# A change to a kernel

A Trainium2 kernel in Tile. Each change is traced through the code before it is run; then its result is given, and at the end why.

## The inputs

From the reference program:

~~~python
D_MODEL = 2048
BATCH = 1
SEQ = 512
DEPTH = 1
DEC_BATCH = 8
DEC_SEQ = 1
PAST_LEN = 4096
PAGE_SIZE = 128
DN_HEADS = 8
DN_DK = 128
DN_DV = 128
DN_QK = DN_HEADS * DN_DK
DN_V = DN_HEADS * DN_DV
CONV_W = 4
CONV_CH = 2 * DN_QK + DN_V
CHUNK = 64
S5_CH = D_MODEL // 2
S5_GROUP = 16
S5_GROUPS = S5_CH // S5_GROUP
S5_STATE = 64
FFN_HIDDEN = -((-8 * D_MODEL) // (3 * 256)) * 256
IN_SIZES = (DN_QK, DN_QK, DN_V, DN_V, DN_HEADS, DN_HEADS, S5_CH, D_MODEL, D_MODEL)
IN_DIM = DN_QK + DN_QK + DN_V + DN_V + DN_HEADS + DN_HEADS + S5_CH + D_MODEL + D_MODEL
NORM_EPS = 1e-6
L2_EPS = 1e-6
kernel_name = "hybrid_gdn_s5_decoder_step"
_first_inputs = setup_inputs
_narrow_inputs = setup_inputs
~~~

The reference program's inputs, by name, type and shape:

~~~text
x_prompt: float32 [1, 512, 2048]
x_sample: float32 [8, 1, 2048]
state_dn_conv: float32 [1, 8, 3, 3072]
state_dn_ssm: float32 [1, 8, 8, 128, 128]
state_s5_re: float32 [1, 8, 64, 64]
state_s5_im: float32 [1, 8, 64, 64]
norm1: float32 [1, 2048]
w_in: float32 [1, 2048, 9232]
dn_conv_w: float32 [1, 4, 3072]
dn_a_log: float32 [1, 8]
dn_dt_bias: float32 [1, 8]
dn_norm_w: float32 [1, 128]
w_br_dn: float32 [1, 1024, 2048]
s5_lam_re: float32 [1, 64, 64]
s5_lam_im: float32 [1, 64, 64]
s5_log_dt: float32 [1, 64]
s5_b_re: float32 [1, 64, 64, 16]
s5_b_im: float32 [1, 64, 64, 16]
s5_c_re: float32 [1, 64, 16, 64]
s5_c_im: float32 [1, 64, 16, 64]
s5_d: float32 [1, 1024]
w_glu: float32 [1, 1024, 1024]
w_br_s5: float32 [1, 1024, 2048]
w_out: float32 [1, 2048, 2048]
norm2: float32 [1, 2048]
w_ffn_gate: float32 [1, 2048, 5632]
w_ffn_up: float32 [1, 2048, 5632]
w_ffn_down: float32 [1, 5632, 2048]
norm_f: float32 [2048]
~~~

## The kernel

This version passes the check below. Parts that the changes do not touch are left out, as marked.

~~~python
import math
from contextlib import ExitStack
import concourse.bass as bass
import concourse.tile as tile
from concourse import mybir
from concourse.masks import make_identity
from concourse._compat import with_exitstack
F32 = mybir.dt.float32
F32R = mybir.dt.float32r
AF = mybir.ActivationFunctionType
ALU = mybir.AluOpType
AX = mybir.AxisListType
PSUM = bass.MemoryType.PSUM
DRAM = bass.MemoryType.DRAM
P = 128
D = 2048
NTOK = 512
NB = 8
T = NTOK + NB
HF = T // 2
KD = D // P
FF = 5632
HEADS = 8
EPS = 1e-6
NEG = -150.0
HP = 400
C_Q, C_K, C_V, C_Z, C_BA, C_U, C_GD, C_GS = 0, 1024, 2048, 3072, 4096, 4112, 5136, 7184
# ... lines 28 to 37 left out
):
    nc = tc.nc
    V, G, A, PE = nc.vector, nc.gpsimd, nc.scalar, nc.tensor
    xp = x_prompt[0]
    xs = x_sample.rearrange("b l d -> (b l) d")
    w_in, w_br_dn, w_glu, w_br_s5, w_out = w_in[0], w_br_dn[0], w_glu[0], w_br_s5[0], w_out[0]
    w_ffn_gate, w_ffn_up, w_ffn_down = w_ffn_gate[0], w_ffn_up[0], w_ffn_down[0]
    cp = ctx.enter_context(tc.tile_pool(name="cp", bufs=1))
    wp = ctx.enter_context(tc.tile_pool(name="wp", bufs=2))
    dp = ctx.enter_context(tc.tile_pool(name="dp", bufs=1, space=DRAM))
    pm = ctx.enter_context(tc.tile_pool(name="pm", bufs=2, space=PSUM))
    ps_s, big_s, gp_s = (ctx.enter_context(ExitStack()) for _ in range(3))
    ps = ps_s.enter_context(tc.tile_pool(name="ps", bufs=2, space=PSUM))
    big = big_s.enter_context(tc.tile_pool(name="big", bufs=6))
    def slot(name):
        return big.tile([P, 8, T], F32R, tag="slot", name=name)
    def pmt(name="m", tag="m"):
        return pm.tile([P, 512], F32, tag=tag, name=name)
    def halves(ap):
        return ap.rearrange("p (a b) -> p a b", a=2)
    def lo_part(out, full, hi):
        V.tensor_tensor(out, full, hi.bitcast(F32), ALU.subtract)
    def weights(src, k0, nk, col):
        raw = wp.tile([P, 8, P], F32, tag="raw", name="raw", bufs=3)
        hi = wp.tile([P, 8, P], F32R, tag="whi", name="whi")
        lo = wp.tile([P, 8, P], F32R, tag="wlo", name="wlo")
        nc.sync.dma_start(
            raw[:, :nk], src[k0 * P:(k0 + nk) * P, col:col + P].rearrange("(k p) m -> p k m", p=P))
        A.activation(hi[:, :nk], raw[:, :nk], AF.Copy)
        lo_part(lo[:, :nk], raw[:, :nk], hi[:, :nk])
        return hi, lo
    def product(src, row0, col, xs_, name="pt"):
        pt = ps.tile([P, 2, 512], F32, tag="pt", name=name)
# ... lines 71 to 82 left out
    ident = cp.tile([P, P], F32, name="ident")
    make_identity(nc, ident)
    ones = cp.tile([P, P], F32, name="ones")
    G.memset(ones, 1.0)
    triu = cp.tile([P, P], F32, name="triu")
    G.affine_select(out=triu, in_=ones, pattern=[[1, P]], compare_op=ALU.is_ge, fill=0.0,
                    base=0, channel_multiplier=-1)
    mneg = cp.tile([P, 2, P], F32, name="mneg")
    G.memset(mneg, 0.0)
    G.affine_select(out=mneg[:, 0], in_=mneg[:, 0], pattern=[[1, P]], compare_op=ALU.is_gt,
                    fill=NEG, base=0, channel_multiplier=-1)
    G.affine_select(out=mneg[:, 1], in_=mneg[:, 1], pattern=[[1, P]], compare_op=ALU.is_ge,
                    fill=NEG, base=0, channel_multiplier=-1)
    neghalf = cp.tile([P, 16], F32, name="neghalf")
    G.memset(neghalf, -0.5)
    def rsqrt(t):
        n = t.shape[1]
        G.tensor_tensor(t, t, neghalf[0:t.shape[0], 0:n], ALU.pow)
    vecs = cp.tile([P, 2, P], F32, name="vecs")
# ... lines 102 to 107 left out
    def load_vectors():
        with tc.tile_pool(name="vr", bufs=1) as vr:
            rows = vr.tile([P, 2, P], F32, name="rows")
# ... lines 111 to 121 left out
    HT = []
# ... lines 123 to 126 left out
    with tc.tile_pool(name="x0", bufs=1) as x0:
        xt = [x0.tile([P, D], F32, name=f"x{c}") for c in range(5)]
        ss = x0.tile([P, 5, 2], F32, name="ss")
        junk = x0.tile([P, D // 2], F32, name="junk")
# ... lines 131 to 170 left out
        hd = x0.tile([P, KD, NB], F32, name="hd")
# ... lines 172 to 178 left out
    usc = [dp.tile([P, T], F32, name=f"usc{i}") for i in range(8)]
    ysc = [dp.tile([P, T], F32, name=f"ysc{i}") for i in range(8)]
    g5sc = [dp.tile([P, T], F32, name=f"g5sc{i}") for i in range(8)]
    gates = [[dp.tile([P, T], F32, name=f"gate{j}_{i}") for i in range(KD)] for j in range(2)]
    bb = cp.tile([P, 5, 8], F32, name="bb")
    gg = cp.tile([P, 5, 8], F32, name="gg")
    egc = cp.tile([P, 4, 8], F32, name="egc")
    negc = cp.tile([P, 4, 8], F32, name="negc")
    gcs = cp.tile([P, 4, 8], F32, name="gcs")
    egl = cp.tile([P, 4, 8], F32, name="egl")
    ekd = cp.tile([P, 4, 8], F32, name="ekd")
    decv = cp.tile([P, 2, 8, 8], F32, name="decv")
    def beta_decay():
        with tc.tile_pool(name="bap", bufs=1) as bp:
            bc = bp.tile([P, 2, 8], F32, name="bc")
# ... lines 194 to 197 left out
            bsb = bp.tile([16, T], F32, name="bsb")
# ... lines 199 to 203 left out
            tb = bp.tile([P, 5, 16], F32, name="tb")
# ... lines 205 to 208 left out
            xa = bp.tile([P, 5, 8], F32, name="xa")
            V.tensor_tensor(xa, tb[:, :, 8:16], bc[:, 1:2].to_broadcast([P, 5, 8]), ALU.add)
            e = bp.tile([P, 5, 8], F32, name="e")
            V.scalar_tensor_tensor(e, xa, -1.0, xa, op0=ALU.mult, op1=ALU.min)
            A.activation(e, e, AF.Exp)
            den = bp.tile([P, 5, 8], F32, name="den")
# ... lines 215 to 217 left out
            z2 = bp.tile([P, 5, 8], F32, name="z2")
            V.tensor_tensor(z2, e, e, ALU.mult)
            q = bp.tile([P, 5, 8], F32, name="q")
# ... lines 221 to 238 left out
            dv = bp.tile([8, 2, 8, 8], F32, name="dv")
            eg = bp.tile([8, 2, 8], F32, name="eg")
# ... lines 241 to 248 left out
    def s5_setup(pp, sp, s5m):
        rows = sp.tile([32, 3, P], F32, name="s5rows")
        dtc = sp.tile([32, 2], F32, name="dtc")
# ... lines 252 to 254 left out
        dk = sp.tile([32, 2], F32, name="dk")
        dq = sp.tile([32, 2], F32, name="dq")
        di = sp.tile([32, 2], mybir.dt.int32, name="di")
# ... lines 258 to 274 left out
        lam = sp.tile([P, 3, 32], F32, name="lam")
# ... lines 276 to 278 left out
        def tl(name):
            if name not in names:
                names[name] = sp.tile([P, 32], F32, name="s5" + name)
            return names[name]
        def tt(o, a, b, op):
            V.tensor_tensor(o, a, b, op)
            return o
        def ts(o, a, s1, op0, s2=None, op1=None):
            if s2 is None:
                V.tensor_scalar(o, a, s1, None, op0=op0)
            else:
                V.tensor_scalar(o, a, s1, s2, op0=op0, op1=op1)
            return o
        def stt(o, a, s, b, op0, op1):
            V.scalar_tensor_tensor(o, a, s, b, op0=op0, op1=op1)
            return o
        M, S, AD = ALU.mult, ALU.subtract, ALU.add
# ... lines 296 to 309 left out
        NA = 7
        def tla(name):
            return sp.tile([P, NA, 32], F32, tag="ang" + name, name="ang" + name)
# ... lines 313 to 333 left out
        t2, sn, cs = tla("kf"), tla("sn"), tla("cs")
# ... lines 335 to 342 left out
        sc = pp.tile([P, NA, 2, 32], F32, name="sc")
# ... lines 344 to 356 left out
        apow = pp.tile([P, 3, 2, 32], F32, name="apow")
        ai_n = pp.tile([P, 3, 32], F32, name="ai_n")
# ... lines 359 to 361 left out
        def square(ore, oim, re, im):
            tt(tmp, im, im, M)
            tt(oim, re, im, M)
            ts(oim, oim, 2.0, M)
            tt(ore, re, re, M)
            tt(ore, ore, tmp, S)
# ... lines 368 to 370 left out
        rho = pp.tile([P, 32], F32, name="rho")
# ... lines 372 to 390 left out
        bbar = pp.tile([P, 2, 32, 16], F32, name="bbar")
        cc = pp.tile([P, 2, 32, 16], F32, name="cc")
        braw = sp.tile([P, 2, 32, 16], F32, name="braw")
        t1 = sp.tile([P, 32, 16], F32, name="t1")
# ... lines 395 to 416 left out
    GB = 4
    NCK = NTOK // 8
    def cmul(eng, tp, out, inp, sre, sim, nim, n):
        t1 = tp.tile([P, 2, GB, 64], F32, tag="cma", name="cm1")[:, :, :, 0:n]
        t2 = tp.tile([P, 2, GB, 64], F32, tag="cmb", name="cm2")[:, :, :, 0:n]
        sh = [P, GB, n]
        eng.tensor_tensor(t1, inp, sre.unsqueeze(1).unsqueeze(3).to_broadcast([P, 2, GB, n]), ALU.mult)
        eng.tensor_tensor(t2[:, 0], inp[:, 1], nim.unsqueeze(2).to_broadcast(sh), ALU.mult)
        eng.tensor_tensor(t2[:, 1], inp[:, 0], sim.unsqueeze(2).to_broadcast(sh), ALU.mult)
        eng.tensor_tensor(out, t1, t2, ALU.add)
    def u_tile(i, upp):
        pt = product(w_in, 0, C_U + i * P, HT)
        us = gp.tile([P, T], F32, tag="gtile", name="us")
        A.activation(halves(us), pt[:, :, 0:HF], AF.Copy)
        up = upp[:, i]
        V.tensor_copy(up[:, 0:NTOK].rearrange("p (l n) -> p l n", l=8),
                      us[:, 0:NTOK].rearrange("p (n l) -> p l n", l=8))
        V.tensor_copy(up[:, NTOK:T], us[:, NTOK:T])
        nc.sync.dma_start(usc[i], up)
    def gate_tile(t):
        j, i = t // KD, t % KD
        pt = product(w_in, 0, (C_GD, C_GS)[j] + i * P, HT)
        gt = gp.tile([P, T], F32, tag="gate", name="gate")
        with tc.high_priority(offset=HP):
            A.activation(halves(gt), pt[:, :, 0:HF], AF.Sigmoid)
            nc.sync.dma_start(gates[j][i], gt)
    def s5_steps(upp):
        with ExitStack() as es:
            s5m = slot("s5m").bitcast(F32).rearrange("p a b -> p (a b)")
            sp = es.enter_context(tc.tile_pool(name="s5c", bufs=1))
            su_s = es.enter_context(ExitStack())
            su = su_s.enter_context(tc.tile_pool(name="s5u", bufs=1))
            apow, ai_n, rot, rho, bbar, cc = s5_setup(sp, su, s5m)
            x0 = sp.tile([P, 2, 2, 8, 16], F32, name="x0s")
            pfin = sp.tile([P, 2, 32], F32, name="pfin")
            sfin = sp.tile([P, 2, 2, 8, 16], F32, name="sfin")
            for i, src in enumerate((state_s5_re, state_s5_im)):
                xr = su.tile([P, 2, P], F32, name="xr", bufs=2)
# ... lines 455 to 462 left out
            s1 = es.enter_context(tc.tile_pool(name="s5w", bufs=1))
            s2 = es.enter_context(tc.tile_pool(name="s5x", bufs=2))
            tz = [s5m[:, j * 1024:(j + 1) * 1024].rearrange("p (g m) -> p g m", g=8) for j in range(2)]
            Q = s5m[:, 2048:3072].rearrange("p (r g l c) -> p r g l c", r=2, g=GB, l=8)
            uz = [s1.tile([P, 8, 80], F32, name=f"uz{j}") for j in range(2)]
            bd = s1.tile([P, 2, GB, 2, 16], F32, name="bd")
# ... lines 469 to 471 left out
            def tables(bt):
                gs = slice(bt * GB, (bt + 1) * GB)
                T_, U_ = tz[bt % 2], uz[bt % 2]
# ... lines 475 to 480 left out
                W = s1.tile([P, 2, GB, 9, 16], F32, name="W")
# ... lines 482 to 493 left out
                QT = s2.tile([P, GB, 2, P], F32, name="QT")
# ... lines 495 to 507 left out
                kd = s1.tile([32, GB, P], F32, name="kd")
# ... lines 509 to 514 left out
                E = s2.tile([P, 2, GB, NCK], F32, name="E")
                G.memset(E[:, 0, :, 0:1], 1.0)
                G.memset(E[:, 1, :, 0:1], 0.0)
                for i in range(6):
# ... lines 519 to 522 left out
                    t1 = s1.tile([P, 2, GB, 32], F32, name="et1")
                    t2 = s1.tile([P, 2, GB, 32], F32, name="et2")
# ... lines 525 to 529 left out
                WR = s2.tile([P, GB, 2, P], F32, name="WR")
# ... lines 531 to 535 left out
            def states(bt):
                gs = slice(bt * GB, (bt + 1) * GB)
                T_, U_ = tz[bt % 2], uz[bt % 2]
                QT, E = st[bt]["QT"], st[bt]["E"]
                rz = s1.tile([P, 2, GB, NCK], F32, name="rz")
# ... lines 541 to 544 left out
                bs = s1.tile([P, 2, GB, 72], F32, name="bs")
# ... lines 546 to 558 left out
                v1 = s1.tile([P, 2, GB, NCK], F32, name="v1")
                v2 = s1.tile([P, 2, GB, NCK], F32, name="v2")
# ... lines 561 to 575 left out
                X = s2.tile([P, GB, 2, 73], F32, name="X")
# ... lines 577 to 585 left out
                d1 = s1.tile([P, 2, GB, 8], F32, name="d1")
# ... lines 587 to 591 left out
            def outputs(bt):
                gs = slice(bt * GB, (bt + 1) * GB)
                T_, U_ = tz[bt % 2], uz[bt % 2]
                WR, X = st[bt]["WR"], st[bt]["X"]
                ys = s1.tile([P, 8, 72], F32, name="ys")
# ... lines 597 to 608 left out
            def finish(bt):
                yt = gp.tile([P, T], F32, tag="gtile", name="yt")
                nc.sync.dma_start(yt, ysc[bt])
                V.scalar_tensor_tensor(yt, upp[:, bt], dskip[:, bt:bt + 1], yt, op0=ALU.mult, op1=ALU.add)
                gt = gp.tile([P, T], F32, tag="gtile", name="gt")
                A.activation(gt[:, 0:NTOK].rearrange("p (n l) -> p l n", l=8),
                             yt[:, 0:NTOK].rearrange("p (l n) -> p l n", l=8), AF.Gelu_apprx_tanh)
                A.activation(gt[:, NTOK:T], yt[:, NTOK:T], AF.Gelu_apprx_tanh)
                nc.sync.dma_start(g5sc[bt], gt)
# ... lines 618 to 632 left out
            for r, (po, so) in enumerate(((p_s5_re, s_s5_re), (p_s5_im, s_s5_im))):
# ... lines 634 to 637 left out
                fs = gp.tile([P, T], F32, tag="gtile", name="fs")[:, 0:3 * P].rearrange("p (a m) -> p a m", a=3)
# ... lines 639 to 644 left out
    def decode(dec, dd, de, ohi, olo):
        q_, k_, v_, z_ = (dec[:, i].rearrange("p h b -> p (h b)") for i in range(4))
        def t64(name):
            return dd.tile([P, 64], F32, name=name)
        kqn = dd.tile([P, 2, 64], F32, name="kqn")
# ... lines 650 to 653 left out
        nr = dd.tile([P, 1], F32, name="nr")
# ... lines 655 to 663 left out
        for b in range(NB):
            st = de.tile([P, 8, P], F32, name="st", bufs=8)
# ... lines 666 to 678 left out
        be = decv[:, 1].rearrange("p h b -> p (h b)")
# ... lines 680 to 693 left out
        on = dd.tile([64, 1], F32, name="on")
# ... lines 695 to 704 left out
        vr = dd.tile([64, P], F32, name="vr")
        V.tensor_copy(vr, pvt[0:64, 0:P])
        vsc = dp.tile([8, 8, P], F32, name="vsc")
# ... lines 708 to 710 left out
        for b in range(NB):
            st = sts[b]
            vb = de.tile([P, 8, P], F32, name="vb")
# ... lines 714 to 719 left out
    def dn_steps(ohi, olo):
        with ExitStack() as es:
            d1 = es.enter_context(tc.tile_pool(name="d1", bufs=1))
            nc.sync.dma_start(s_dn_conv[0, :, 0:2, :], state_dn_conv[0, :, 1:3, :])
            hsum = d1.tile([P, 24, 8], F32, name="hsum")
            with tc.tile_pool(name="dh", bufs=1) as dh:
                hr = dh.tile([24, 3072], F32, name="hr")
                nc.sync.dma_start(hr, state_dn_conv[0].rearrange("b i c -> (b i) c"))
                ht = dh.tile([P, 24, 8, 3], F32, name="ht")
# ... lines 729 to 734 left out
                h2 = dh.tile([P, 24, 8], F32, name="h2")
# ... lines 736 to 740 left out
            u0 = d1.tile([P, 4, 32], F32, name="u0")
            with tc.tile_pool(name="dg", bufs=1) as dg:
                u0g = dg.tile([16, 32, 32], F32, name="u0g")
# ... lines 744 to 748 left out
            ub = [d1.tile([P, 4, P], F32, name=f"ub{j}") for j in range(2)]
            l64 = [d1.tile([64, 4, 64], F32, name=f"l64{j}") for j in range(2)]
            for t in ub + l64:
                G.memset(t, 0.0)
            xdsc = [dp.tile([4, 4, 32, 32], F32, name=f"xdsc{j}") for j in range(2)]
            uisc = [dp.tile([4, 4, 32, 32], F32, name=f"uisc{j}") for j in range(2)]
            dec = d1.tile([P, 4, 8, 8], F32, name="dec")
            d2s = es.enter_context(ExitStack())
            d2 = d2s.enter_context(tc.tile_pool(name="d2", bufs=2))
            hd = {}
            def conv_tile(h, s):
                c0, ti = ((C_K, 8), (C_Q, 0), (C_V, 16))[s]
                t = ti + h
                if s == 0:
                    hd[h] = dict(kq=d2.tile([P, 2, T], F32, name="kq", bufs=3), tail=d2.tile([P, 3, 11], F32, name="tail"))
                if s == 2:
                    hd[h]["vv"] = d2.tile([P, T], F32, name="vv", bufs=3)
                dst = hd[h]["vv"] if s == 2 else hd[h]["kq"][:, s]
                pt = product(w_in, 0, c0 + h * P, HT)
                pre = d2.tile([P, 3 + T], F32, name="pre")
                G.memset(pre[:, 0:3], 0.0)
                A.activation(halves(pre[:, 3:3 + T]), pt[:, :, 0:HF], AF.Copy)
                yc = d2.tile([P, T], F32, name="yc", bufs=1)
# ... lines 772 to 780 left out
            def z_tile(h):
                pt = product(w_in, 0, C_Z + h * P, HT)
                zs = d2.tile([P, T], F32, name="zs")
                A.activation(halves(zs), pt[:, :, 0:HF], AF.Silu)
                G.tensor_copy(dec[:, 3, h], zs[:, NTOK:T])
                hd[h]["zs"] = zs
            def conv_state(h):
                pcr = pmt("pcr", "e")
                for s in range(3):
                    PE.transpose(pcr[0:11, s * P:(s + 1) * P], hd[h]["tail"][:, s], ident)
                crow = gp.tile([P, T], F32, tag="gtile", name="crow")[0:11, 0:3 * P].rearrange("p (s c) -> p s c", s=3)
                V.tensor_copy(crow.rearrange("p s c -> p (s c)"), pcr[0:11, 0:384])
                for s, ti in enumerate((8, 0, 16)):
                    c = (ti + h) * P
                    nc.sync.dma_start(p_dn_conv[0, 0, :, c:c + P], crow[0:3, s])
                    nc.sync.dma_start(s_dn_conv[0, :, 2, c:c + P], crow[3:11, s])
            def prep(h):
                kq = hd[h]["kq"]
                sq = d2.tile([P, 2, NTOK], F32, tag="g4", name="sq")
# ... lines 800 to 805 left out
                sse = d2.tile([P, 8], F32, name="sse")
                V.tensor_scalar(sse, pss[:, 0:8], EPS, None, op0=ALU.add)
                rkq = d2.tile([P, 8], F32, name="rkq")
                V.tensor_copy(rkq, sse)
                rsqrt(rkq)
                irk = d2.tile([P, 4], F32, name="irk")
                V.tensor_tensor(irk, sse[:, 0:4], rkq[:, 0:4], ALU.mult)
                dj = d2.tile([P, 4], F32, name="dj")
                V.tensor_tensor(dj, rkq[:, 0:4], rkq[:, 0:4], ALU.mult)
                V.tensor_tensor(dj, dj, bb[:, 0:4, h], ALU.mult)
                kdc = d2.tile([P, 4], F32, name="kdc")
                V.tensor_tensor(kdc, dj, ekd[:, :, h], ALU.mult)
                gam = d2.tile([P, 4, 2, P], F32, tag="g4", name="gam")
# ... lines 819 to 825 left out
                xpm = d2.tile([P, 4, 2, P], F32, name="xpm")
# ... lines 827 to 834 left out
                xm = gp.tile([P, T], F32, tag="gtile", name="xm")[:, 0:NTOK].rearrange("p (c i) -> p c i", c=4)
# ... lines 836 to 840 left out
                dx = d2.tile([P, 32, 32], F32, tag="g4", name="dx")
                nc.sync.dma_start(dx.rearrange("p j i -> p (j i)"),
                                    xds.rearrange("c b j i -> (c b) (j i)").unsqueeze(0).to_broadcast([8, 16, 1024]))
                uu = d2.tile([P, 4, 32], F32, name="uu")
                G.tensor_copy(uu, u0)
                tm = d2.tile([P, 4, 32], F32, name="tm", bufs=1)
# ... lines 847 to 857 left out
            def invert(h):
# ... lines 859 to 864 left out
                uc = d2.tile([P, 4, 32], F32, name="uc", bufs=1)
# ... lines 866 to 868 left out
                lc = d2.tile([P, 4, 32], F32, name="lc", bufs=1)
# ... lines 870 to 873 left out
                zt = d2.tile([P, 4, 32], F32, name="zt", bufs=1)
# ... lines 875 to 893 left out
                zt2 = d2.tile([P, 4, 64], F32, name="zt2", bufs=1)
# ... lines 895 to 903 left out
                kdt = d2.tile([P, 4, P], F32, name="kdt", bufs=1)
                vt = d2.tile([P, 4, P], F32, name="vt", bufs=1)
# ... lines 906 to 914 left out
            def chunk(h, cs):
                kq = hd[h]["kq"]
                xpm = hd[h]["xpm"]
                U = hd[h]["U"]
                kdt = hd[h]["kdt"]
                vt = hd[h]["vt"]
                if cs[0] == 0:
                    hd[h]["ot"] = d2.tile([P, 4, P], F32, name="ot", bufs=1)
                    S = None
                else:
                    S = hd[h]["S"]
                ot = hd[h]["ot"]
                for c in cs:
                    tsl = slice(c * P, (c + 1) * P)
                    pa = pmt("pa")
                    if c:
                        PE.matmul(pa[:, 0:P], kq[:, 0, tsl], S, start=True, stop=True)
                        PE.matmul(pa[:, P:2 * P], kq[:, 1, tsl], S, start=True, stop=True)
                        r = d2.tile([P, P], F32, name="r")
                        V.scalar_tensor_tensor(r, pa[:, 0:P], negc[:, c, h:h + 1], vt[:, c],
                                               op0=ALU.mult, op1=ALU.add)
                        o1 = d2.tile([P, P], F32, name="o1")
# ... lines 937 to 941 left out
                    w = d2.tile([P, P], F32, name="w")
# ... lines 943 to 945 left out
                    Sn = d2.tile([P, P], F32, name="S")
# ... lines 947 to 952 left out
                    S = Sn
                hd[h]["S"] = S
            def output(h):
                S = hd[h]["S"]
# ... lines 957 to 960 left out
                oss = d2.tile([P, 4], F32, name="oss")
                osq = d2.tile([P, P], F32, name="osq")
                for c in range(4):
                    A.activation(osq, ot[:, c], AF.Square, accum_out=oss[:, c:c + 1])
                rq = d2.tile([P, 4], F32, name="rq")
# ... lines 966 to 975 left out
                of = gp.tile([P, T], F32, tag="gtile", name="of")[:, 0:NTOK]
# ... lines 977 to 999 left out
            with tc.tile_pool(name="dd", bufs=1) as dd, tc.tile_pool(name="de", bufs=2) as de, \
                    tc.tile_pool(name="dt", bufs=4) as dt:
                yield dt
                yield from decode(dec, dd, de, ohi, olo)
    gp = gp_s.enter_context(tc.tile_pool(name="gp", bufs=2))
# ... lines 1005 to 1018 left out
    for _ in s5:
# ... lines 1020 to 1031 left out
    OT = [(ohi[:, k], olo[:, k]) for k in range(8)]
# ... lines 1033 to 1035 left out
    for k in range(8):
        gf = gl.tile([P, T], F32, tag="gtile", name="gf")
# ... lines 1038 to 1041 left out
    for i in range(8):
        pt = product(w_glu, 0, i * P, G5)
        sg = gl.tile([P, T], F32, tag="gtile", name="sg")
        A.activation(halves(sg), pt[:, :, 0:HF], AF.Sigmoid)
        gf = gl.tile([P, T], F32, tag="gtile", name="gf")
# ... lines 1047 to 1051 left out
    GT = [(ghi[:, k], glo[:, k]) for k in range(8)]
    def s5_part(t, out, gl):
        gs = gl.tile([P, T], F32, tag="gtile", name="gs")
        nc.sync.dma_start(gs, gates[1][t])
        pt = product(w_br_s5, 0, t * P, GT)
        V.tensor_tensor(halves(out), pt[:, :, 0:HF], halves(gs), ALU.mult)
    m2 = slot("m2").bitcast(F32)
    for t in range(8):
        s5_part(t, m2[:, t], gl)
        next(dn, None)
    for _ in dn:
        pass
    gp_s.close()
    acc_ = [slot("acc0").bitcast(F32), slot("acc1").bitcast(F32)]
    def acc(t):
        return acc_[t // 8][:, t % 8]
    fin = big_s.enter_context(tc.tile_pool(name="fin", bufs=1))
    rstd2 = fin.tile([P, T], F32, name="rstd2")
    asc = [dp.tile([P, T], F32, name=f"asc{t}") for t in range(KD)]
    def squares(pool):
        ssq = pool.tile([P, T], F32, name="ssq", bufs=1)
        sqt = pool.tile([P, T], F32, name="sqt", bufs=1)
        def add(t, x):
            if t == 0:
                A.activation(ssq, x, AF.Square)
            else:
                A.activation(sqt, x, AF.Square)
                (V if t == KD - 1 else G).tensor_tensor(ssq, ssq, sqt, ALU.add)
        def rstd():
            pr = pmt("pr")
            for c in range(4):
                PE.matmul(pr[:, c:c + 1], ssq[:, c * P:(c + 1) * P], ones[:, 0:1], start=True, stop=True)
            PE.matmul(pr[0:NB, 4:5], ssq[:, NTOK:T], ones[:, 0:1], start=True, stop=True)
            rt = cp.tile([P, 5], F32, name="rt")
            G.memset(rt, 1.0)
            V.tensor_scalar(rt[:, 0:4], pr[:, 0:4], 1.0 / D, EPS, op0=ALU.mult, op1=ALU.add)
            V.tensor_scalar(rt[0:NB, 4:5], pr[0:NB, 4:5], 1.0 / D, EPS, op0=ALU.mult, op1=ALU.add)
            rsqrt(rt)
            return rt
        return add, rstd
    XS = {}
    NAMES = ("B11", "B21", "T2", "T1", "T3", "T4", "B22")
    XS["T3"] = fin.tile([P, 8, T], F32R, name="xt3")
    def parts(x, q):
        return x[:, q, 0:HF], x[:, q, HF:T]
    def put(name, q, src, scale=None):
        hi, lo = parts(XS[name], q)
        if scale is None:
            A.activation(hi, src, AF.Copy)
            lo_part(lo, src, hi)
        else:
            A.activation(hi, src, AF.Copy, scale=scale)
            V.scalar_tensor_tensor(lo, src, scale, hi.bitcast(F32), op0=ALU.mult, op1=ALU.subtract)
    with tc.tile_pool(name="xdp", bufs=1) as xdp:
        xdt = fin.tile([P, KD, NB], F32, name="xdt")
        xd = xdp.tile([NB, D], F32, name="xd")
# ... lines 1108 to 1112 left out
    with tc.tile_pool(name="mp", bufs=8) as mp, tc.tile_pool(name="mq", bufs=2) as mq:
        add_squares, rstd = squares(mq)
        for m in range(2):
            MT = []
            for i in range(8):
                t = m * 8 + i
                gd = mq.tile([P, T], F32, name="gd")
# ... lines 1120 to 1122 left out
                else:
                    gs = mq.tile([P, T], F32, name="gs")
# ... lines 1125 to 1128 left out
                mhi = mp.tile([P, T], F32R, name="mhi")
                mlo = mp.tile([P, T], F32R, name="mlo")
# ... lines 1131 to 1136 left out
            for t in range(KD):
                a = acc(t)
                if m == 0:
                    xt = mq.tile([P, 4, P], F32, name="xt")
# ... lines 1141 to 1153 left out
                if t < 8:
                    A.activation(a, a, AF.Copy, scale=sc)
                    put("B11", t, a[:, 0:HF])
                    t1 = mq.tile([P, HF], F32, name="t1", bufs=1)
                    G.tensor_tensor(t1, a[:, HF:T], a[:, 0:HF], ALU.subtract)
                    put("T1", t, t1)
                else:
                    q = t - 8
                    b = acc(q)
                    t3 = mq.tile([P, HF], F32, name="t3")
                    t2 = mq.tile([P, HF], F32, name="t2")
                    put("B21", q, a[:, 0:HF], sc)
                    V.scalar_tensor_tensor(t3, a[:, HF:T], sc, b[:, HF:T], op0=ALU.mult, op1=ALU.subtract)
                    G.tensor_tensor(t2, t3, b[:, 0:HF], ALU.add)
                    put("T2", q, t2)
                    put("T3", q, t3)
                    V.scalar_tensor_tensor(b[:, 0:HF], a[:, 0:HF], sc, t2, op0=ALU.mult, op1=ALU.subtract)
                    A.activation(b[:, HF:T], a[:, HF:T], AF.Copy, scale=sc)
        rt = rstd()
    ps_s.close()
    px_ = ctx.enter_context(tc.tile_pool(name="px", bufs=1, space=PSUM))
    def bank(tag, bufs=1):
        return px_.tile([P, 512], F32, tag=tag, name="p" + tag, bufs=bufs)[:, 0:HF]
    pair = []
    def split_tiles(kp):
        if pair:
            hi, lo = pair.pop()
            return hi[:, 4:4 + kp], lo[:, 4:4 + kp]
        hi = wp.tile([P, 8, P], F32R, tag="whi", name="whi")
        lo = wp.tile([P, 8, P], F32R, tag="wlo", name="wlo")
        if kp <= 4:
            pair.append((hi, lo))
        return hi[:, 0:kp], lo[:, 0:kp]
    def strassen(A_, kp, X, sp, rep):
        def comb(a, b, op):
            t = sp.tile([P, (kp + 3) // 4 * 4, P], F32, tag="s", name="s")[:, 0:kp]
            G.tensor_tensor(t, a, b, op)
            return t
        def prod(o, w, name, start=True):
            hi, lo = split_tiles(kp)
            A.activation(hi, w, AF.Copy)
            lo_part(lo, w, hi)
            for q in range(kp):
                xhi, xlo = X(name, q)
                for i, (w_, x_) in enumerate(((hi, xhi), (hi, xlo), (lo, xhi))):
                    PE.matmul(o, w_[:, q], x_, start=start and q == 0 and i == 0, stop=q == kp - 1 and i == 2,
                              skip_group_check=not start)
        x = bank("x", 2)
        prod(x, A_[0][0], "B11")
        rep("p1", x)
        yield
        z = bank("z")
        prod(z, A_[0][1], "B21")
        rep("11", z)
        s1 = comb(A_[1][0], A_[1][1], ALU.add)
        s2 = comb(s1, A_[0][0], ALU.subtract)
        prod(x, s2, "T2", start=False)
        rep("u2", x)
        y = bank("y")
        prod(y, s1, "T1")
        s4 = comb(A_[0][1], s2, ALU.subtract)
        s3 = comb(A_[0][0], A_[1][0], ALU.subtract)
        prod(x, s3, "T3", start=False)
        rep("u3", x)
        rep("22", y)
        yield
        prod(x, A_[1][1], "T4", start=False)
        rep("21", x)
        prod(y, s4, "B22", start=False)
        rep("12", y)
    def run(streams):
        last = None
        for g in streams:
            next(g)
            if last:
                next(last, None)
            next(g)
            last = g
        next(last, None)
    def block(src, k0, nk, col, pool):
        raw = pool.tile([P, 8, P], F32, tag="raw", name="raw", bufs=3 if pool is wp else None)
        nc.sync.dma_start(
            raw[:, 0:nk], src[k0 * P:(k0 + nk) * P, col:col + P].rearrange("(k p) m -> p k m", p=P))
        return raw
    NP = FF // (2 * P)
    hsc = [dp.tile([P, 4, HF], F32, name=f"hsc{i}") for i in range(NP)]
    r2 = halves(rstd2)
    with tc.tile_pool(name="rw", bufs=4) as rw, tc.tile_pool(name="sp", bufs=4) as sp, \
            tc.tile_pool(name="fp", bufs=2) as fp:
# ... lines 1243 to 1246 left out
        b22 = [fp.tile([P, 4, HF], F32, tag="hu", name="b22") for _ in range(2)]
        for j in range(2):
            A.activation(b22[j], acc_[0][:, 4 * j:4 * j + 4, HF:T], AF.Copy)
        XS["B22"] = slot("xB22")
        for q in range(8):
            put("B22", q, b22[q // 4][:, q % 4])
        sgate = [None]
        first = [True]
        def rstd_rows():
            prb = [pmt("prb0"), pmt("prb1")]
            for c in range(4):
                PE.matmul(prb[0][:, c * P:(c + 1) * P], rt[:, c:c + 1].to_broadcast([P, P]), ident, start=True, stop=True)
            PE.matmul(prb[1][:, 0:NB], rt[0:NB, 4:5].to_broadcast([NB, P]), ident[0:NB, 0:NB], start=True, stop=True)
            V.tensor_copy(rstd2[:, 0:NTOK], prb[0])
            V.tensor_copy(rstd2[:, NTOK:T], prb[1][:, 0:NB])
        def up_or_gate(i, up):
            src = w_ffn_up if up else w_ffn_gate
            A_ = [[block(src, 8 * j, 8, (2 * i + n) * P, rw if n else wp) for j in range(2)] for n in range(2)]
            c = fp.tile([P, 4, HF], F32, tag="hu" if up else "hg", name="hu" if up else "hg")
            tmp = {}
            def rep(step, o):
                if step in ("p1", "u2", "u3"):
                    tmp[step] = fp.tile([P, HF], F32, name=step, bufs=1)
                    A.activation(tmp[step], o, AF.Copy)
                    return
                j = (int(step[0]) - 1) * 2 + int(step[1]) - 1
                d = c[:, j]
                if step == "21":
                    if up:
                        V.tensor_tensor(d, o, sgate[0][:, j], ALU.mult)
                    else:
                        V.tensor_tensor(d, o, r2[:, 0], ALU.mult)
                    return
                V.tensor_tensor(d, o, tmp[{"11": "p1", "12": "u2", "22": "u3"}[step]], ALU.add)
                if not up:
                    G.tensor_tensor(d, d, r2[:, j % 2], ALU.mult)
                else:
                    G.tensor_tensor(d, d, sgate[0][:, j], ALU.mult)
                if step == "12":
                    if up:
                        nc.sync.dma_start(hsc[i], c)
                    else:
                        A.activation(c, c, AF.Silu)
                        for n in range(2):
                            G.tensor_tensor(c[:, 2 * n:2 * n + 2], c[:, 2 * n:2 * n + 2], r2, ALU.mult)
                        sgate[0] = c
            g = strassen(A_, 8, lambda name, q: parts(XS[name], q), sp, rep)
            yield next(g)
            if first[0]:
                rstd_rows()
                first[0] = False
            yield next(g)
            next(g, None)
        run(up_or_gate(i, up) for i in range(NP) for up in range(2))
    big_s.close()
    CHUNKS = (3, 4, 4, 4, 4, 3)
    with tc.tile_pool(name="hs", bufs=12) as hs, tc.tile_pool(name="cf", bufs=1) as cf, \
            tc.tile_pool(name="ac", bufs=1) as ac, tc.tile_pool(name="rw2", bufs=2) as rw2, \
            tc.tile_pool(name="sp2", bufs=4) as sp2, tc.tile_pool(name="f2", bufs=1) as f2:
        accs = [ac.tile([P, 4, HF], F32, name=f"ac{i}") for i in range(8)]
        add_squares, rstd = squares(f2)
        def half(name):
            return hs.tile([P, 4, 2, HF], F32R, tag="hs", name=name)
        def prepare(q0, kp):
            X = {n: half("x" + n) for n in NAMES[:5]}
            late = cf.tile([P, 2, 4, HF], F32, name="late")
            def put2(name, q, src):
                hi, lo = X[name][:, q, 0], X[name][:, q, 1]
                A.activation(hi, src, AF.Copy)
                lo_part(lo, src, hi)
            for q in range(kp):
                f = cf.tile([P, 6, HF], F32, name="f", bufs=2)
                nc.sync.dma_start(f[:, 0:3], hsc[q0 + q][:, 0:3])
                nc.sync.dma_start(late[:, 1, q], hsc[q0 + q][:, 3])
                b11, b12, b21, t1, t3, t2 = (f[:, i] for i in range(6))
                b22 = late[:, 1, q]
                G.tensor_tensor(t1, b12, b11, ALU.subtract)
                G.tensor_tensor(t3, b22, b12, ALU.subtract)
                G.tensor_tensor(t2, t3, b11, ALU.add)
                G.tensor_tensor(late[:, 0, q], b21, t2, ALU.subtract)
                for name, src in (("B11", b11), ("B21", b21), ("T2", t2), ("T1", t1), ("T3", t3)):
                    put2(name, q, src)
                yield X
            for i, name in enumerate(("T4", "B22")):
                X[name] = half("x" + name)
                for q in range(kp):
                    put2(name, q, late[:, i, q])
            yield X
        def down(q0, kp, i, X, first, last):
            A_ = []
            for n in range(2):
                raw = block(w_ffn_down, 2 * q0, 2 * kp, (2 * i + n) * P, rw2 if n else wp)
                v = raw[:, 0:2 * kp].rearrange("p (q h) m -> p h q m", h=2)
                A_.append([v[:, 0], v[:, 1]])
            a = accs[i]
            if first:
                for n in range(2):
                    nc.sync.dma_start(a[:, 2 * n:2 * n + 2].rearrange("p a b -> p (a b)"), asc[2 * i + n])
            def rep(step, o):
                j = {"p1": 0, "u2": 1, "u3": 3}.get(step)
                if j is None:
                    j = (int(step[0]) - 1) * 2 + int(step[1]) - 1
                V.tensor_tensor(a[:, j], o, a[:, j], ALU.add)
            yield from strassen(A_, kp, lambda name, q: (X[name][:, q, 0], X[name][:, q, 1]), sp2, rep)
            if last:
                for n in range(2):
                    finish(2 * i + n, a[:, 2 * n:2 * n + 2].rearrange("p a b -> p (a b)"))
        yt = []
        def finish(t, a):
            if t == 0:
                yt.extend(half(f"yt{c}").bitcast(F32).rearrange("p a b c -> p (a b c)")[:, 0:D] for c in range(5))
            add_squares(t, a)
            A.activation(a, a, AF.Copy, scale=nf[:, t:t + 1])
            py = pmt("pyt")
            for c in range(4):
                PE.transpose(py[:, c * P:(c + 1) * P], a[:, c * P:(c + 1) * P], ident)
            for c in range(4):
                if c % 2:
                    V.tensor_copy(yt[c][:, t * P:(t + 1) * P], py[:, c * P:(c + 1) * P])
                else:
                    A.activation(yt[c][:, t * P:(t + 1) * P], py[:, c * P:(c + 1) * P], AF.Copy)
            pyd = pmt("pyd", "e")
            PE.transpose(pyd[0:NB, 0:P], a[:, NTOK:T], ident)
            A.activation(yt[4][0:NB, t * P:(t + 1) * P], pyd[0:NB, 0:P], AF.Copy)
        def streams():
            q0 = 0
            nxt = prepare(0, CHUNKS[0])
            for c, kp in enumerate(CHUNKS):
                X = None
# ... lines 1376 to 1395 left out
_INS = ['x_prompt', 'x_sample', 'state_dn_conv', 'state_dn_ssm', 'state_s5_re', 'state_s5_im',
# ... lines 1397 to 1399 left out
_OUTS = [((1, 512, 2048), 'float32'), ((8, 1, 2048), 'float32'),
# ... lines 1401 to 1404 left out
def kernel(**inputs):
# ... lines 1406 to 1412 left out
    for name in _INS:
        a = _np.ascontiguousarray(inputs[name])
        arrays[f"in_{name}_dram"] = a
        args.append(nc.dram_tensor(f"in_{name}_dram", a.shape, _mybir.dt.from_np(a.dtype), kind="ExternalInput").ap())
    for i, (shape, dtype) in enumerate(_OUTS):
        dt = _mybir.dt.from_np(_np.dtype(dtype))
        args.append(nc.dram_tensor(f"out_{i}_dram", shape, dt, kind="ExternalOutput").ap())
# ... lines 1420 to 1424 left out
~~~

## The check

Each version is built for the chip and then run in the instruction-level simulator with its race detector on. The run must end, and the outputs must be finite and agree with the reference within bounds. A version can fail by a data race, a semaphore race, a deadlock, NaN or inf, wrong values, a read of memory that it has not written, or a refusal by the build. The simulator fills memory that was never written with NaN and refuses most reads of bytes that still belong to an earlier tile. Tile gives a tile its slot at its first write; tiles of one tag take their slots in the order in which the code first writes them, while other ready work may be reordered; a deadlock over slots is found when the kernel is built.

## Change 1, to the kernel above

~~~diff
--- before.py
+++ after.py
@@ -43,12 +43,13 @@
     w_in, w_br_dn, w_glu, w_br_s5, w_out = w_in[0], w_br_dn[0], w_glu[0], w_br_s5[0], w_out[0]
     w_ffn_gate, w_ffn_up, w_ffn_down = w_ffn_gate[0], w_ffn_up[0], w_ffn_down[0]
     cp = ctx.enter_context(tc.tile_pool(name="cp", bufs=1))
-    wp = ctx.enter_context(tc.tile_pool(name="wp", bufs=2))
+    wp_s = ctx.enter_context(ExitStack())
+    wp = wp_s.enter_context(tc.tile_pool(name="wp", bufs=2, side="right"))
     dp = ctx.enter_context(tc.tile_pool(name="dp", bufs=1, space=DRAM))
     pm = ctx.enter_context(tc.tile_pool(name="pm", bufs=2, space=PSUM))
-    ps_s, big_s, gp_s = (ctx.enter_context(ExitStack()) for _ in range(3))
+    ps_s, gp_s = (ctx.enter_context(ExitStack()) for _ in range(2))
     ps = ps_s.enter_context(tc.tile_pool(name="ps", bufs=2, space=PSUM))
-    big = big_s.enter_context(tc.tile_pool(name="big", bufs=6))
+    big = ctx.enter_context(tc.tile_pool(name="big", bufs=6))
     def slot(name):
         return big.tile([P, 8, T], F32R, tag="slot", name=name)
     def pmt(name="m", tag="m"):
@@ -1065,12 +1066,13 @@
     acc_ = [slot("acc0").bitcast(F32), slot("acc1").bitcast(F32)]
     def acc(t):
         return acc_[t // 8][:, t % 8]
-    fin = big_s.enter_context(tc.tile_pool(name="fin", bufs=1))
+    x3 = ctx.enter_context(tc.tile_pool(name="x3", bufs=1))
+    fin_s = ctx.enter_context(ExitStack())
+    fin = fin_s.enter_context(tc.tile_pool(name="fin", bufs=1))
     rstd2 = fin.tile([P, T], F32, name="rstd2")
     asc = [dp.tile([P, T], F32, name=f"asc{t}") for t in range(KD)]
-    def squares(pool):
-        ssq = pool.tile([P, T], F32, name="ssq", bufs=1)
-        sqt = pool.tile([P, T], F32, name="sqt", bufs=1)
+    def squares(pool, at=None):
+        ssq, sqt = at or [pool.tile([P, T], F32, name=n, bufs=1) for n in ("ssq", "sqt")]
         def add(t, x):
             if t == 0:
                 A.activation(ssq, x, AF.Square)
@@ -1091,7 +1093,7 @@
         return add, rstd
     XS = {}
     NAMES = ("B11", "B21", "T2", "T1", "T3", "T4", "B22")
-    XS["T3"] = fin.tile([P, 8, T], F32R, name="xt3")
+    XS["T3"] = x3.tile([P, 8, T], F32R, tag="x3", name="xt3")
     def parts(x, q):
         return x[:, q, 0:HF], x[:, q, HF:T]
     def put(name, q, src, scale=None):
@@ -1174,23 +1176,13 @@
     px_ = ctx.enter_context(tc.tile_pool(name="px", bufs=1, space=PSUM))
     def bank(tag, bufs=1):
         return px_.tile([P, 512], F32, tag=tag, name="p" + tag, bufs=bufs)[:, 0:HF]
-    pair = []
-    def split_tiles(kp):
-        if pair:
-            hi, lo = pair.pop()
-            return hi[:, 4:4 + kp], lo[:, 4:4 + kp]
-        hi = wp.tile([P, 8, P], F32R, tag="whi", name="whi")
-        lo = wp.tile([P, 8, P], F32R, tag="wlo", name="wlo")
-        if kp <= 4:
-            pair.append((hi, lo))
-        return hi[:, 0:kp], lo[:, 0:kp]
-    def strassen(A_, kp, X, sp, rep):
+    def strassen(A_, kp, X, parts_of, sp, rep):
         def comb(a, b, op):
             t = sp.tile([P, (kp + 3) // 4 * 4, P], F32, tag="s", name="s")[:, 0:kp]
             G.tensor_tensor(t, a, b, op)
             return t
         def prod(o, w, name, start=True):
-            hi, lo = split_tiles(kp)
+            hi, lo = parts_of()
             A.activation(hi, w, AF.Copy)
             lo_part(lo, w, hi)
             for q in range(kp):
@@ -1252,6 +1244,8 @@
             put("B22", q, b22[q // 4][:, q % 4])
         sgate = [None]
         first = [True]
+        def wparts():
+            return [wp.tile([P, 8, P], F32R, tag=t, name=t) for t in ("whi", "wlo")]
         def rstd_rows():
             prb = [pmt("prb0"), pmt("prb1")]
             for c in range(4):
@@ -1290,7 +1284,7 @@
                         for n in range(2):
                             G.tensor_tensor(c[:, 2 * n:2 * n + 2], c[:, 2 * n:2 * n + 2], r2, ALU.mult)
                         sgate[0] = c
-            g = strassen(A_, 8, lambda name, q: parts(XS[name], q), sp, rep)
+            g = strassen(A_, 8, lambda name, q: parts(XS[name], q), wparts, sp, rep)
             yield next(g)
             if first[0]:
                 rstd_rows()
@@ -1298,45 +1292,70 @@
             yield next(g)
             next(g, None)
         run(up_or_gate(i, up) for i in range(NP) for up in range(2))
-    big_s.close()
+    fin_s.close()
+    wp_s.close()
     CHUNKS = (3, 4, 4, 4, 4, 3)
-    with tc.tile_pool(name="hs", bufs=12) as hs, tc.tile_pool(name="cf", bufs=1) as cf, \
-            tc.tile_pool(name="ac", bufs=1) as ac, tc.tile_pool(name="rw2", bufs=2) as rw2, \
-            tc.tile_pool(name="sp2", bufs=4) as sp2, tc.tile_pool(name="f2", bufs=1) as f2:
-        accs = [ac.tile([P, 4, HF], F32, name=f"ac{i}") for i in range(8)]
-        add_squares, rstd = squares(f2)
+    HW = 8 * HF
+    with tc.tile_pool(name="hs", bufs=9) as hs, tc.tile_pool(name="sp2", bufs=4) as sp2, \
+            tc.tile_pool(name="cl", bufs=1) as cl:
+        def flat(ap):
+            return ap.rearrange("p a b -> p (a b)")
+        def quad(ap):
+            return ap.rearrange("p (a b) -> p a b", a=4)
+        raw_c = flat(slot("raws").bitcast(F32))
+        wx = [flat(slot("wx0")), flat(slot("wx1")), flat(x3.tile([P, 8, T], F32R, tag="x3", name="wx2"))]
+        fl = flat(slot("fl").bitcast(F32))
+        accs = [quad(flat(slot(f"ac{i}").bitcast(F32))[:, j * 4 * HF:(j + 1) * 4 * HF]) for i in range(2) for j in range(4)]
+        f_ = [fl[:, i * 6 * HF:(i + 1) * 6 * HF].rearrange("p (a b) -> p a b", a=6) for i in range(2)]
+        late = [quad(fl[:, 12 * HF:16 * HF]), cl.tile([P, 4, HF], F32, name="late")]
+        wslots = [[quad(w[:, HW + i * 512:HW + (i + 1) * 512]) for w in wx[0:2]] for i in range(4)]
+        wslots += [[quad(wx[2][:, HW + (2 * i + j) * 512:HW + (2 * i + j + 1) * 512]) for j in range(2)] for i in range(2)]
+        turn_ = {"f": 0, "raw": 0, "w": 0, "h": 0}
+        def nth(kind, n):
+            i = turn_[kind]
+            turn_[kind] = (i + 1) % n
+            return i
+        def w_slots(kp):
+            return [v[:, 0:kp] for v in wslots[nth("w", 6)]]
         def half(name):
+            i = nth("h", 12)
+            if i < 3:
+                return wx[i][:, 0:HW].rearrange("p (a b c) -> p a b c", a=4, b=2)
             return hs.tile([P, 4, 2, HF], F32R, tag="hs", name=name)
+        ssq = [flat(f_[i][:, 0:2]) for i in range(2)]
+        add_squares, rstd = squares(None, ssq)
         def prepare(q0, kp):
             X = {n: half("x" + n) for n in NAMES[:5]}
-            late = cf.tile([P, 2, 4, HF], F32, name="late")
             def put2(name, q, src):
                 hi, lo = X[name][:, q, 0], X[name][:, q, 1]
                 A.activation(hi, src, AF.Copy)
                 lo_part(lo, src, hi)
             for q in range(kp):
-                f = cf.tile([P, 6, HF], F32, name="f", bufs=2)
+                f = f_[nth("f", 2)]
                 nc.sync.dma_start(f[:, 0:3], hsc[q0 + q][:, 0:3])
-                nc.sync.dma_start(late[:, 1, q], hsc[q0 + q][:, 3])
+                nc.sync.dma_start(late[1][:, q], hsc[q0 + q][:, 3])
                 b11, b12, b21, t1, t3, t2 = (f[:, i] for i in range(6))
-                b22 = late[:, 1, q]
+                b22 = late[1][:, q]
                 G.tensor_tensor(t1, b12, b11, ALU.subtract)
                 G.tensor_tensor(t3, b22, b12, ALU.subtract)
                 G.tensor_tensor(t2, t3, b11, ALU.add)
-                G.tensor_tensor(late[:, 0, q], b21, t2, ALU.subtract)
+                G.tensor_tensor(late[0][:, q], b21, t2, ALU.subtract)
                 for name, src in (("B11", b11), ("B21", b21), ("T2", t2), ("T1", t1), ("T3", t3)):
                     put2(name, q, src)
                 yield X
             for i, name in enumerate(("T4", "B22")):
                 X[name] = half("x" + name)
                 for q in range(kp):
-                    put2(name, q, late[:, i, q])
+                    put2(name, q, late[i][:, q])
             yield X
         def down(q0, kp, i, X, first, last):
             A_ = []
             for n in range(2):
-                raw = block(w_ffn_down, 2 * q0, 2 * kp, (2 * i + n) * P, rw2 if n else wp)
-                v = raw[:, 0:2 * kp].rearrange("p (q h) m -> p h q m", h=2)
+                r = nth("raw", 4)
+                raw = raw_c[:, r * 1024:r * 1024 + 2 * kp * P].rearrange("p (k m) -> p k m", m=P)
+                nc.sync.dma_start(raw, w_ffn_down[2 * q0 * P:2 * (q0 + kp) * P, (2 * i + n) * P:(2 * i + n + 1) * P]
+                                  .rearrange("(k p) m -> p k m", p=P))
+                v = raw.rearrange("p (q h) m -> p h q m", h=2)
                 A_.append([v[:, 0], v[:, 1]])
             a = accs[i]
             if first:
@@ -1347,14 +1366,15 @@
                 if j is None:
                     j = (int(step[0]) - 1) * 2 + int(step[1]) - 1
                 V.tensor_tensor(a[:, j], o, a[:, j], ALU.add)
-            yield from strassen(A_, kp, lambda name, q: (X[name][:, q, 0], X[name][:, q, 1]), sp2, rep)
+            yield from strassen(A_, kp, lambda name, q: (X[name][:, q, 0], X[name][:, q, 1]), lambda: w_slots(kp), sp2, rep)
             if last:
                 for n in range(2):
                     finish(2 * i + n, a[:, 2 * n:2 * n + 2].rearrange("p a b -> p (a b)"))
         yt = []
         def finish(t, a):
             if t == 0:
-                yt.extend(half(f"yt{c}").bitcast(F32).rearrange("p a b c -> p (a b c)")[:, 0:D] for c in range(5))
+                yt.extend(hs.tile([P, 4, 2, HF], F32R, tag="hs", name=f"yt{c}").bitcast(F32)
+                          .rearrange("p a b c -> p (a b c)")[:, 0:D] for c in range(5))
             add_squares(t, a)
             A.activation(a, a, AF.Copy, scale=nf[:, t:t + 1])
             py = pmt("pyt")
~~~

### Trace

**1. The hunks, in order.**
- a) Pool `wp` moves to `side="right"` under its own `wp_s`. `big` moves to `ctx`, so its six `slot` buffers stay open to the end.
- b) `x3` (one buffer) is split from `fin`, which gets `fin_s`. `squares` may take given memory.
- c) `xt3` gets tag `x3`.
- d) `split_tiles` goes; `strassen` takes `parts_of`.
- e) `wparts` gives `whi`/`wlo` tiles in the up/gate phase.
- f) `fin_s` and `wp_s` close before the down phase. There, `raw_c`, `wx`, `fl`, `accs`, `f_`, `late` and `wslots` become views of `slot` tiles and one `x3` tile. `hs` drops to 9 buffers and `turn_` counts ring positions.
- g) `prepare` uses `f_` and `late`; `down` uses `raw_c`; `strassen` gets `w_slots`.
- h) `yt` takes five `hs` tiles directly.

**2. Extents of the views.** A slot is 8·520 = 4160 fp32, or 16640 B per partition, and HF = 260.
- `raw_c`: the last start is 3·1024 and the longest piece is 2·4·128 = 1024, ending at 4096.
- `wx`: HW = 2080, and the last weight piece ends at 2080 + 4·512 = 4128. The `half` view is 0:2080 as 4·2·260, so it does not meet the weights.
- `fl`: `f_` covers 0:1560 and 1560:3120, and `late[0]` covers 3120:4160.
- `accs`: `j*1040` to 4160.

All lie inside 4160. `quad` of 512 gives [P,4,128] and of 1040 gives [P,4,260], as the users need. `flat(f_[i][:, 0:2])` is 520 = T.

**3. Does the static weight ring keep its data?** `prod` takes `w_slots`, then emits the ACT write, the Vector write and all matmuls before the next `prod`. Position n+6 is therefore written after position n's reads in program order, and Tile tracks that WAR. `lo_part(lo, w, hi)` reads SBUF and writes SBUF on Vector, which is legal. The ring closes.

**4. Does the raw ring of four suffice?** Stream 0 takes pieces 0 and 1; stream 1 takes 2 and 3. In `run`, `next(g)` for stream 1 comes first, then `next(last, None)` finishes stream 0. Only then does stream 2's first `next` load pieces 0 and 1. `A_[1][1]` of stream 0, its last raw read, has been emitted by then. This closes.

**5. `half`, positions mod 12.** Chunk 0 takes 0 to 6 and chunk 1 takes 7 to 13. Positions 12 and 13 (chunk 1's T4 and B22) overwrite `wx0` and `wx1`, which held chunk 0's B11 and B21. Being views of one live tile, they are ordered only by program order and not by a release. Chunk 0's last B11 and B21 reads are in stream 7's first two parts. Where `streams` makes the final `next` on `prepare` is left out, so whether this is safe cannot be settled here. If that call comes after stream 7 has been advanced twice, the order holds.

**6. `hs` with nine buffers at the end.** There are 42 halves. The last chunk holds positions 35 to 41: 35, 39, 40 and 41 are in `hs`, and 36 to 38 are in `wx`. Four live tiles plus five `yt` tiles make 9, which fits exactly.

**7. `ssq` and `sqt` on `f_`.** They are first written in the last chunk's `finish`, after every `prepare` piece that its streams need. `t == 0` writes `ssq` whole, and `sqt` is written before each add. This closes.

**8. How many `slot` tiles does the down phase make?** The named calls are `slot("raws")`, `slot("wx0")`, `slot("wx1")` and `slot("fl")`: four. Then comes
`accs = [quad(flat(slot(f"ac{i}").bitcast(F32))[:, j * 4 * HF:...]) for i in range(2) for j in range(4)]`.
At first sight this is two tiles, ac0 and ac1, making six in all. But the call to `slot` stands inside the element expression, which is evaluated for every (i, j). It therefore runs eight times. Each run is a fresh `big.tile([P, 8, T], F32R, tag="slot", ...)`, and a repeated name does not return an old tile. So `accs` rests on eight full tiles, each using one quarter. The phase has 4 + 8 = 12 tiles of tag `slot` against `bufs=6`.

**9. Could they share slots over time?** A slot is returned after all accessors of its tile.
- `raw_c`, `wx0`, `wx1` and `fl` are used through the last chunk.
- `accs[i]` is loaded in chunk 0 by `nc.sync.dma_start(a[:, 2 * n:2 * n + 2]..., asc[2 * i + n])`, added to by `V.tensor_tensor(a[:, j], o, a[:, j], ALU.add)` in each chunk, and read in `finish` under `if last`.

All twelve are live from chunk 0 to chunk 5.

**10. The first trips.** Once the earlier phase's slot tiles are done, six slots come free. `fl`, `wx0`, `wx1` and `raws` take four, then `accs[0]` and `accs[1]` take the other two. Stream 2's load is the first write of `accs[2]` and finds none free.

The earliest release among the down-phase holders is that of `accs[0]`, after its `finish` in the last chunk. That needs stream 0 of chunks 1 to 5, whose products use PSUM tags `x` (two buffers), `y` and `z` (one each), first written in code order. Stream 2's `rep("11", z)` adds into `accs[2]`, and so cannot run before its load. Until it does, the `z` bank is not released and stream 3's `z` cannot be written, let alone those of chunk 1.

So `accs[2]` waits for `accs[0]`, which waits for products behind the `z` bank that `accs[2]` holds. The cycle does not depend on engine timing.

**11. Could an earlier refusal for space come first?** Pools reserve by tag and `bufs`, so the extra calls cost no bytes.
- New down phase: 99840 (`big`) + 16640 (`x3`) + 74880 (`hs`) + 8192 (`sp2`) + 4160 (`cl`) = 203712.
- Old: `hs` 99840 + `cf` 20800 + `ac` 33280 + `rw2` 8192 + `sp2` 8192 + `f2` 4160 + `wp` 28672 = 203136.

Growth is 576 B. The printed `cp` tiles come to about 5140 B, giving 208852 against roughly 212992 (208 KiB, as the Trainium skill's SBUF page counts it). Nothing printed passes the limit. The Trainium skill does not say how `side="right"` is treated; `wp` alone sits there and closes after `fin`.

**12. Weighing.** The certain fault is step 8: eight slot tiles for `accs` where two were counted, twelve live tiles over six slots. It arises on every schedule and is met while slots are assigned at build. The possible overwrite of step 5 would need a run to appear, so it ranks behind. The forecast is a deadlock over slots, found by the build.

Verdict before the run: it deadlocks (chance of passing: 4 in 100).

### Result

The version deadlocked.

~~~text
DeadlockException: Deadlock detected!
Tile ac0_28636 (needed by I-28920, InstDMACopy from kernel.py::1363) is waiting for a slot of tag 'slot' of pool 'big' (bufs=6); all of that tag's slots are held by ac0_28634, ac0_28635, fl_28633, raws_28629, wx0_28630, wx1_28631.
Tile xB21_29672 (needed by I-29684, InstActivation from kernel.py::1331) is waiting for a slot of tag 'hs' of pool 'hs' (bufs=9); all of that tag's slots are held by xB11_28782, xB21_28783, xB22_28700, xT1_28643, xT1_28785, xT2_28784, xT3_28644, xT3_28786, xT4_28693.
Tile s_29230 (needed by I-29231, InstTensorTensor from kernel.py::1182) is waiting for a slot of tag 's' (without tag= or offset=, a tile's tag is its name) of pool 'sp2' (bufs=4); all of that tag's slots are held by s_29087, s_29115, s_29202, s_29204.
If the tiles on a line above must be live at the same time, raise bufs= for their tag or give some of them another tag.
  line 1440, in kernel: with _tile.TileContext(nc, schedule_with_timeline_sim=True) as tc:
~~~

## Trying a fix

Steps 8 to 10 found this. The message's ac0_28636, loaded by I-28920, is the third `slot("ac0")` tile, that is `accs[2]`; ac0_28634, ac0_28635, fl, raws, wx0 and wx1 hold all six. One `slot` call per `i` must serve four quarters. The `hs` and `sp2` lines likely follow from it.

~~~diff
--- before.py
+++ after.py
@@ -1306,5 +1306,6 @@
         wx = [flat(slot("wx0")), flat(slot("wx1")), flat(x3.tile([P, 8, T], F32R, tag="x3", name="wx2"))]
         fl = flat(slot("fl").bitcast(F32))
-        accs = [quad(flat(slot(f"ac{i}").bitcast(F32))[:, j * 4 * HF:(j + 1) * 4 * HF]) for i in range(2) for j in range(4)]
+        ac_ = [flat(slot(f"ac{i}").bitcast(F32)) for i in range(2)]
+        accs = [quad(a[:, j * 4 * HF:(j + 1) * 4 * HF]) for a in ac_ for j in range(4)]
         f_ = [fl[:, i * 6 * HF:(i + 1) * 6 * HF].rearrange("p (a b) -> p a b", a=6) for i in range(2)]
         late = [quad(fl[:, 12 * HF:16 * HF]), cl.tile([P, 4, HF], F32, name="late")]
~~~

The down phase then makes 4 + 2 = 6 tiles of tag `slot` for six buffers, and the quarters end at 4160, so views and space stay as planned. The main risk is step 5: positions 12 and 13 overwrite `wx0` and `wx1`, in code order set by left-out lines of `streams`. If the last `next` on `prepare` comes when the next chunk begins, stream 7 has already read both. That placement is likely, so a pass is favoured. Chance of passing: 80 in 100.

The patched version passed the check.

The run confirms that one `slot` call per `i` closes the deadlock, and that six tiles fit `bufs=6` under the check; the patched version was not run on a chip. The patch cures the fault and gives up no part of the change. It leaves `big` no spare buffer. The forecast's placing of the last `next` on `prepare` was a guess at left-out lines; the pass agrees with it without showing it. No other printed `slot` call repeats the slip.

## Why change 1 failed

The deciding rule is that each `tile()` call makes a new tile, whatever its name, and that tiles of one tag share that tag's `bufs` slots. It comes from the code and the message. Before the change, `accs` also made eight tiles, but their names `ac0` to `ac7` served as eight tags in pool `ac`, so each had a buffer of its own and waited for none of the others.

On a chip. The build stops while the instructions are being ordered, so no program exists and nothing reaches a chip.

The trace in hindsight. Steps 8 and 10 decided it, and both hold: the first counts the runs of `slot`, the second names the tile that would wait.

One detail of step 1 f) is false: `late` is not wholly a view, since `late[1]` is a tile of its own from pool `cl`, which step 11 does count.

Step 5's possible overwrite of `wx0` and `wx1` leans on left-out parts of `streams`. Those lines stand unchanged in the patched version, which passed, as does the space that step 11 weighed.

To carry over. When separate tiles are replaced by views of a few large ones, count how often the allocating call runs: in the element expression of a comprehension it makes a new tile per element. Compare the tiles alive together with the tag's `bufs`.
